# A change to a kernel

A Trainium2 kernel in Tile. Each change is traced through the code before it is run; then its result is given, and at the end why.

## The inputs

From the reference program:

~~~python
D_MODEL = 1024
BATCH = 1
SEQ = 512
DEPTH = 2
N_META = 16
CHUNK = 128
PAD = (-N_META) % CHUNK
RET_HEADS = 4
RET_DK = 48
RET_DV = 96
RET_QK = RET_HEADS * RET_DK
RET_W = RET_HEADS * RET_DV
POOL_WINDOWS = (2, 4, 8, 16)
POOL_GROUP = 64
POOL_W = len(POOL_WINDOWS) * POOL_GROUP
FOX_HEADS = 6
FOX_DH = 64
FOX_W = FOX_HEADS * FOX_DH
D_MIX = RET_W + POOL_W + FOX_W
IN_SPLITS = (RET_QK, RET_QK, RET_W, RET_W, POOL_W, FOX_W, FOX_W, FOX_W, FOX_HEADS)
D_IN = sum(IN_SPLITS)
D_FF = -(-8 * D_MODEL // (3 * 256)) * 256
ROPE_BASE = 10000.0
LN_EPS = 1e-5
NEG_INF = -1e30
ALPHA = (2.0 * DEPTH) ** 0.25
BETA = (8.0 * DEPTH) ** -0.25
kernel_name = 'hymba_style_retention_pool_fox_deepnorm'
_drawn_inputs = setup_inputs
def setup_inputs(seed: int = 0) -> dict:
    key = jax.random.key(seed)
    ks = jax.random.split(key, 20)
    f32 = jnp.float32
    x = jax.random.normal(ks[0], (BATCH, SEQ, D_MODEL), f32)
    meta = jax.random.normal(ks[1], (N_META, D_MODEL), f32)
    ln_emb_g = 1.0 + 0.01 * jax.random.normal(ks[2], (D_MODEL,), f32)
    ln_emb_b = 0.01 * jax.random.normal(ks[3], (D_MODEL,), f32)
    w_in = jax.random.normal(ks[4], (DEPTH, D_MODEL, D_IN), f32) * D_MODEL ** -0.5
    b_f = jax.random.uniform(ks[5], (DEPTH, FOX_HEADS), f32, 1.0, 4.0)
    ret_gn_g = 1.0 + 0.01 * jax.random.normal(ks[6], (DEPTH, RET_W), f32)
    pool_w = jax.random.normal(ks[7], (DEPTH, len(POOL_WINDOWS), POOL_GROUP, POOL_GROUP), f32) * POOL_GROUP ** -0.5
    pool_scale = 1.0 + 0.1 * jax.random.normal(ks[8], (DEPTH, POOL_W), f32)
    w_out = jax.random.normal(ks[9], (DEPTH, D_MIX, D_MODEL), f32) * (D_MIX ** -0.5) * BETA
    ln1_g = 1.0 + 0.01 * jax.random.normal(ks[10], (DEPTH, D_MODEL), f32)
    ln1_b = 0.01 * jax.random.normal(ks[11], (DEPTH, D_MODEL), f32)
    w_ffn1 = jax.random.normal(ks[12], (DEPTH, D_MODEL, D_FF), f32) * D_MODEL ** -0.5
    w_ffn3 = jax.random.normal(ks[13], (DEPTH, D_MODEL, D_FF), f32) * D_MODEL ** -0.5
    w_ffn2 = jax.random.normal(ks[14], (DEPTH, D_FF, D_MODEL), f32) * (D_FF ** -0.5) * BETA
    ln2_g = 1.0 + 0.01 * jax.random.normal(ks[15], (DEPTH, D_MODEL), f32)
    ln2_b = 0.01 * jax.random.normal(ks[16], (DEPTH, D_MODEL), f32)
    return {'x': x, 'meta': meta, 'ln_emb_g': ln_emb_g, 'ln_emb_b': ln_emb_b,
            'w_in': w_in, 'b_f': b_f, 'ret_gn_g': ret_gn_g, 'pool_w': pool_w,
            'pool_scale': pool_scale, 'w_out': w_out, 'ln1_g': ln1_g, 'ln1_b': ln1_b,
            'w_ffn1': w_ffn1, 'w_ffn3': w_ffn3, 'w_ffn2': w_ffn2,
            'ln2_g': ln2_g, 'ln2_b': ln2_b}
def setup_inputs(seed=0):
    import zlib
    import numpy as np
    out = dict(_drawn_inputs(seed))
    spreads = {}
    factors = {'ln_emb_g': 5.024,
     'ln_emb_b': 5.38,
     'ret_gn_g': 8.0,
     'ln1_g': 3.896,
     'ln1_b': 3.778,
     'ln2_g': 3.724,
     'ln2_b': 3.998}
    for name, (base, spread) in spreads.items():
        noise = np.random.default_rng([zlib.crc32(name.encode()), seed]).standard_normal(out[name].shape)
        drawn = base * np.exp(spread * noise) if base else spread * noise
        out[name] = __import__('jax').numpy.asarray(drawn.astype(out[name].dtype))
    for name, factor in factors.items():
        out[name] = (out[name] * factor).astype(out[name].dtype)
    return out
~~~

## The kernel

This version passes the check below. Parts that the changes do not touch are left out, as marked.

~~~python
from contextlib import ExitStack
import numpy as np
import concourse.bass as bass
import concourse.tile as tile
from concourse import mybir
from concourse._compat import with_exitstack
F32 = mybir.dt.float32
F32R = mybir.dt.float32r
BF16 = mybir.dt.bfloat16
AF = mybir.ActivationFunctionType
ALU = mybir.AluOpType
AX = mybir.AxisListType
PSUM = bass.MemoryType.PSUM
P = 128
D = 1024
KD = D // P
SEQ = 512
NM = 16
T = SEQ + NM
DFF = 2816
KF = DFF // P
KH = KF // 2
HEAD = 3
DEPTH = 2
ALPHA = (2.0 * DEPTH) ** 0.25
EPS = 1e-5
NA, NB = 272, 256
CH = [(0, 16), (16, 144), (144, 272), (272, 400), (400, 528)]
N_IN = 21
PV_L = 40
LAG = dict(T=16.0, g2=3.0, y2=2.0, q=1.5, kb=4.25, fb=3.21, q_1=1.5, kb_1=5.0, fb_1=3.45, rot=8.62, vt=2.86, kt=3.84, kv=1.23, kvo=2.5, rs=2.5, ro=6.35, rp=0.69, f=12.8, a=5.62, b=0.77, v0=9.72, k=3.2, s=0.99, p=2.78, pt=1.24, mt=2.77, u=5.1, rm=3.74, pm=3.74, mx=3.25, y=0.8, st=2.25, ap=2.42, g=2.1, ga=8.46, gn=6.42, gt=21.89, gs=0.33, gs2=0.86, gl=2.0, w=10.8, rot_1=10.43, vt_1=1.2, kt_1=6.88, kv_1=0.74, kvo_1=1.6, rs_1=2.81, ro_1=7.28, rp_1=0.48, f_1=11.9, k_1=1.95, s_1=1.7, p_1=2.78, pt_1=1.16, mt_1=2.85, u_1=6.42, rm_1=3.0, pm_1=3.72, mx_1=3.17, y_m0A=0.8, y2_m0A=2.0, st_m0A=3.75, ap_m0A=2.42, y_m0B=1.6, y2_m0B=2.5, st_m0B=2.2, ap_m0B=2.42, y_f0A=0.8, y2_f0A=2.0, st_f0A=3.75, ap_f0A=2.42, y_f0B=1.6, y2_f0B=2.5, st_f0B=3.52, ap_f0B=2.42, y_m1A=0.8, y2_m1A=2.0, st_m1A=3.75, ap_m1A=2.42, y_m1B=1.6, y2_m1B=2.5, st_m1B=2.2, ap_m1B=3.15)
CFG = dict(h0=2, h1=1, h2=0, h3=2, h4=1, h5=2, h6=1, h7=2, g0=2, g1=1, g2=0, g3=0, g4=0, g5=2, g6=2, g7=1, p0=1, p1=0, p2=0, p3=0, p4=0, p5=0, p6=0, p7=0, q0=0, q1=1, q2=0, q3=1, q4=0, q5=1, q6=0, q7=1, pw=2, a3=7, a4=5, e1=7, e2=7, ws=1, wf=0, i0=2, i1=0, i2=0, i3=2, o0=1, o1=1, o2=0, o3=1, o4=1, o5=0, o6=1, o7=1, n0=0, n1=0, n2=1, n3=1, s1=1, s2=0, s3=0, s4=0, s5=1, s6=0, s7=0, t1=1, t2=0, t3=0, t4=1, t5=0, t6=0, t7=0)
# ... lines 33 to 35 left out
class Piece:
    __slots__ = ("fn", "cost", "deps", "prio", "opens", "end")
    def __init__(self, fn, cost, deps, prio):
        self.fn, self.cost, self.deps, self.prio, self.end = fn, cost, deps, prio, None
        self.opens = []
    def holds(self, tag, n, *until):
        self.opens.append((tag, n, until or (self,)))
# ... lines 43 to 46 left out
    def add(self, fn, cost=0.0, deps=(), prio=None):
        self.n += 1
        p = Piece(fn, cost, [d for d in (d if isinstance(d, tuple) else (d, 0.0) for d in deps) if d[0] is not None],
                  (5 if prio is None else prio, self.n))
        self.open.append(p)
        return p
    def fits(self, p):
        for tag, n, _ in p.opens:
# ... lines 55 to 82 left out
def hymba_kernel(ctx: ExitStack, tc: tile.TileContext, d: dict, out: bass.AP):
# ... lines 84 to 86 left out
    xp = ctx.enter_context(tc.tile_pool(name="xp", bufs=1))
    yp = ctx.enter_context(tc.tile_pool(name="yp", bufs=23))
    wp = ctx.enter_context(tc.tile_pool(name="wp", bufs=4))
    rp = ctx.enter_context(tc.tile_pool(name="rp", bufs=3))
    sp = ctx.enter_context(tc.tile_pool(name="sp", bufs=2))
    ps_acc = ctx.enter_context(tc.tile_pool(name="ps_acc", bufs=2, space=PSUM))
    ps_one = ctx.enter_context(tc.tile_pool(name="ps_one", bufs=4, space=PSUM))
    plan = Plan({"acc": 2, "s2": 1, "one": 3, "tmp": 7, "y": 23, "Q": 2})
    late = ctx.enter_context(ExitStack())
    ps_s2 = late.enter_context(tc.tile_pool(name="ps_s2", bufs=1, space=PSUM))
    marks = {}
    def acc():
        return ps_acc.tile([P, 512], F32, tag="acc", name="acc")
    def one():
        return ps_one.tile([P, 512], F32, tag="one", name="one")
    def s2():
        return ps_s2.tile([P, 1024], F32, tag="s2", name="s2")
    def yslot(n=NA):
        return yp.tile([P, NA], F32, tag="y", name="y")[:, :n]
    def sub_lo(eng, lo, full, hi):
        return eng.tensor_tensor(lo, full, hi.bitcast(F32), op=ALU.subtract)
    def cload(name, shape, pool=None):
        t = (pool or const).tile(list(shape), F32, name=f"c_{name}")
        nc.sync.dma_start(t, d[name])
        return t
    chunks = []
    raws, loaded = [], []
    users, wf = {}, {}
    def add_chunks(src, n_total, eng=None):
        ids = []
        for c0 in range(0, n_total, 1024):
            ids.append(len(chunks))
            chunks.append((src[:, c0:min(n_total, c0 + 1024)], min(1024, n_total - c0), eng))
# ... lines 120 to 127 stand in the diff
    split = tuple((c, min(cut, c + (256 if CFG["wf"] else 1024)), nc.vector) for c in range(0, cut, 256 if CFG["wf"] else 1024))
    split += ((cut, 1024, nc.gpsimd),) if cut < 1024 else ()
    def ensure(upto):
        while len(loaded) < len(chunks) and len(loaded) <= upto:
            fetch(len(loaded))
# ... lines 133 to 139 stand in the diff
                for c0, c1, e in eng if type(eng) is tuple else ((0, n, eng),) if eng else split:
# ... lines 141 to 165 stand in the diff
        win_u.append([add_chunks(d["w_in"][l, m], 1024, quarters if l == 0 and m < CFG["pw"] else (None, nc.gpsimd, nc.vector)[CFG[f"i{m}"]] if l and m < 4 else None)
                      for m in range(N_IN)])
        wout_u.append({h: [add_chunks(d["w_out"][l, m], 1024, nc.gpsimd if CFG[f"o{m}"] else nc.vector)
                           for m in range(KD)] for h in "AB"})
        w13_u.append([])
        for fs, cut in ((KH, slice(0, KH * P)), (KF, slice(KH * P, DFF))):
            for f in range(2 * KF)[len(w13_u[l]):2 * fs]:
                w13_u[l].append(add_chunks(d["w13"][l, f], 1024, f"S{1 + f % 2}" if f >= 2 * HEAD else
                                           nc.gpsimd if f < 4 and CFG[f"n{f}"] else nc.vector))
            if l < DEPTH - 1:
                w2_u.append([add_chunks(d["w2a"][m][:, cut], KH * P, nc.vector) for m in (*range(KD), KD - 2)[:8 + (fs == KF)]])
        if l == DEPTH - 1:
            w2_u.append([add_chunks(d["w2b"][k], 1024, nc.vector) for k in range(KF)])
    def mm3(ps, w, j, hi, lo, first, last):
        wh, wl = w[:, 0, j * P:(j + 1) * P], w[:, 1, j * P:(j + 1) * P]
        nc.tensor.matmul(ps, lhsT=wh, rhs=hi, start=first, stop=False)
        nc.tensor.matmul(ps, lhsT=wh, rhs=lo, start=False, stop=False)
        nc.tensor.matmul(ps, lhsT=wl, rhs=hi, start=False, stop=last)
    def unit(u, xs, ks, n, evac, ahead, prio, deps_k, k0=0):
        box = {}
        prev, first = None, None
        q = 2
        for i in range(0, len(ks), q):
            part = ks[i:i + q]
            def fn(i=i, part=part):
                if i == 0:
                    box["ps"] = acc()
                ps = box["ps"][:, :n]
                x = xs()
                for j, k in enumerate(part):
                    c = u[(k - k0) // 8]
                    ensure(c + ahead - (i == 0))
                    mm3(ps, loaded[c], (k - k0) % 8, x[k][0][:, :n] if n == x[k][0].shape[-1] else x[k][0][:, -n:],
                        x[k][1] if n == x[k][1].shape[-1] else x[k][1][:, -n:], i + j == 0, i + j == len(ks) - 1)
                if i + q >= len(ks):
                    evac(ps)
            deps = [dk for k in part for dk in deps_k(k)]
# ... lines 203 to 206 left out
            prev = plan.add(fn, 3 * len(part) * (0.0045 + n / 2400.0), deps, prio)
            first = first or prev
# ... lines 209 to 212 left out
    def stage(units, xs, ks, n_of, evac, deps_k, head=0, halves="AB", ahead=2, prio=9, k0=0):
        done = {}
# ... lines 215 to 233 left out
    xs_ = [xp.tile([P, KD, T], F32R, name=f"x{s}") for s in "hl"]
# ... lines 235 to 239 left out
    def affine_split(y, x, gc, bc, src=None):
# ... lines 241 to 244 left out
    class Norm:
        def __init__(self, half, n, hs, place, alpha=ALPHA):
            self.half, self.n, self.hs, self.seen, self.alpha = half, n, hs, [], alpha
            self.lag = {k: LAG.get(f"{k}_{place}{half}", LAG[k]) for k in ("y", "y2", "st", "ap")}
        def evac(self, m, ps):
            y, i = self.hs[self.half][m], len(self.seen)
            self.seen.append(y)
            if self.alpha == 1.0:
                nc.vector.tensor_tensor(y, y, ps, op=ALU.add)
            else:
                nc.vector.scalar_tensor_tensor(y, y, self.alpha, ps, op0=ALU.mult, op1=ALU.add)
            q = yslot(self.n)
            if i == 1:
                self.s = yslot(self.n)
            if i:
                (nc.gpsimd if CFG[f"s{i}"] else nc.vector).tensor_tensor(self.s, self.seen[0] if i == 1 else self.s, y, op=ALU.add)
            if i == KD - 1:
                nc.vector.tensor_tensor(q, y, y, op=ALU.mult)
            else:
                nc.scalar.activation(out=q, in_=y, func=AF.Square)
            if i == 0:
                self.q = q
            else:
                ins = (nc.gpsimd if CFG[f"t{i}"] else nc.vector).tensor_tensor(self.q, self.q, q, op=ALU.add)
                if i == KD - 1:
                    marks["sums"] = ins
# ... lines 271 to 303 left out
        def finish(self, dones, gcol, bcol, x, prio=2):
            done = dones[-1]
            nb = 3 if self.n == NA else 2
            s0 = plan.add(lambda: self.stats(0), 0.45 + 0.11 * nb, [(done, self.lag["y"])], prio)
            st = plan.add(lambda: self.stats(1), 0.11 * nb, [(done, self.lag["y2"]), s0], prio)
            s0.holds("one", 1, st)
            ap = plan.add(lambda: self.apply(gcol, bcol, x), 0.46, [(st, self.lag["st"])], prio)
            s0.holds("one", 1, ap)
            s0.holds("one", 1)
            st.holds("one", 1)
            st.holds("y", 1, ap)
            dones[0].holds("y", 1, st)
            dones[1].holds("y", 1, s0)
            for p in dones[1:]:
                p.holds("y", 1)
            return [s0, st, ap]
    def whole(x, half, n):
        hs = []
        for hi, lo in x[half]:
            o = hi.shape[-1] - n
            y = yslot(n)
            nc.gpsimd.tensor_tensor(y, hi[:, o:].bitcast(F32), lo[:, o:].bitcast(F32), op=ALU.add)
            hs.append(y)
        return hs
    xin = {}
    def embed_load(ap_, ids):
        for i in ids:
            b = xin[i] = xin["t", i // 3][:, i % 3, :]
            if i == 0:
                nc.sync.dma_start(b[:NM], d["meta"])
            else:
                nc.sync.dma_start(b, d["x"][(i - 1) * P:i * P, :])
    def embed(x):
        ready = {}
        def norm(c):
# ... lines 339 to 345 stand in the diff
            nc.vector.bn_aggr(mv[:np_], st[:np_])
            r = rstd_of(mv[:np_, 1:2], np_, 1, mv[:np_, 0:1] if on_act else None)
            if on_act:
                nc.gpsimd.tensor_tensor(r[:np_, 1:2], r[:np_, 1:2], r[:np_, 0:1], op=ALU.mult)
                marks["norm"] = nc.scalar.activation(out=b[:np_], in_=b[:np_], func=AF.Identity, scale=r[:np_, 0:1],
                                                    bias=r[:np_, 1:2])
            else:
                for j in range(2):
                    nc.vector.tensor_scalar(b[:np_, j * 512:(j + 1) * 512], b[:np_, j * 512:(j + 1) * 512],
                                            mv[:np_, 0:1], r[:np_, 0:1], op0=ALU.subtract, op1=ALU.mult)
        def turn(half, ids, m):
            off = CH[ids[0]][0]
            n = NA if half == "A" else NB
            if m == 0:
                x[half] = x_tiles(half, n)
            tp = one()
            for c in ids:
                s, e = CH[c]
                nc.tensor.transpose(tp[:, s - off:e - off], xin[c][:e - s, m * P:(m + 1) * P], ident[:e - s, :e - s])
            y = yslot(n)
            hi, lo = x[half][m]
            how = CFG["hg"[half == "B"] + str(m)]
            if how == 1:
                nc.scalar.activation(out=y, in_=tp[:, :n], func=AF.Identity, scale=pv[:, m:m + 1],
                                     bias=pv[:, 8 + m:9 + m])
            else:
                nc.vector.tensor_scalar(y, tp[:, :n], pv[:, m:m + 1], pv[:, 8 + m:9 + m], op0=ALU.mult, op1=ALU.add)
            if how:
                his[half, m] = nc.scalar.copy(hi, y)
            else:
                his[half, m] = nc.scalar.activation(out=hi, in_=tp[:, :n], func=AF.Identity, scale=pv[:, m:m + 1],
                                     bias=pv[:, 8 + m:9 + m])
            lows[half, m] = sub_lo(nc.gpsimd if CFG["pq"[half == "B"] + str(m)] else nc.vector, lo, y, hi)
# ... lines 379 to 382 left out
        prev = None
        for c in (0, 1, 2):
            prev = plan.add(lambda c=c: after((lambda: marks["eps"]) if c == 2 else None, norm, c), 0.0, [prev], 0)
        prev = plan.add(lambda: after(lambda: marks["norm"], ensure, 0), 0.0, [prev], 0)
        t = LAG["ga"]
        for half, ids, t, dt in (("A", (0, 1, 2), LAG["ga"], LAG["gs"]), ("B", (3, 4), LAG["gt"], LAG["gs2"])):
            for m in range(KD):
                at_ = plan.add(lambda: None, 0.0, [], 0)
                prev = ready[half, m] = plan.add(lambda half=half, ids=ids, m=m: turn(half, ids, m), 0.47,
                                                 [(at_, t + dt * m), prev], 1)
                if half == "A" and m in (CFG["e1"], CFG["e2"]):
                    prev = plan.add(lambda m=m: after(lambda: his["A", m], ensure, 1 + (m == CFG["e2"])), 0.0, [prev], 1)
            if half == "A":
                for c in (3, 4):
                    at_ = plan.add(lambda: None, 0.0, [], 0)
                    prev = plan.add(lambda c=c: after(lambda: lows["A", CFG[f"a{c}"]], norm, c), 0.0, [(at_, LAG["gn"]), prev], 1)
# ... lines 399 to 411 left out
    def mixing(l, x, ready, ap_):
        def lag(k):
            return LAG.get(f"{k}_{l}", LAG[k])
        last = l == DEPTH - 1
# ... lines 416 to 454 left out
        state = [ap_.tile([P, 2, 192], F32, tag=f"state{i}", name=f"state{i}") for i in range(2)]
# ... lines 456 to 464 left out
        def evac(key, half, ps):
            kind, i = key
            n = ps.shape[-1]
            s = h0[half] + (NA - n if half == "A" else 0)
            e = s + n
            if kind == "rot":
                raw = yslot(n)
                nc.scalar.copy(raw, ps)
                if i == "qA":
                    nc.vector.tensor_scalar(fl[:, s:e], ps[0:6], pv[0:6, c_bf:c_bf + 1], None, op0=ALU.add)
                sw = yslot(n)
                for a in range(4):
                    b = a ^ 1
                    nc.sync.dma_start(sw[32 * b:32 * b + 32], raw[32 * a:32 * a + 32])
                nc.gpsimd.tensor_tensor(raw, raw, C["r"][:, 0, s:e], op=ALU.mult)
                nc.vector.tensor_tensor(sw, sw, C["r"][:, 1, s:e], op=ALU.mult)
                nc.vector.tensor_tensor(qk[i][:, s:e], raw, sw, op=ALU.add)
            elif kind == "kf":
                if i == 2 and half == "A":
                    kb.append(ap_.tile([66, 2, T], F32R, tag="rcs", name="kb2"))
                for j in range(2):
                    r, o = 64 * j, 64 - 64 * j
                    hi = ka[r:r + 64, 2 * i + j, s:e]
                    nc.scalar.copy(hi, ps[r:r + 64])
                    sub_lo(nc.vector, ka[o:o + 64, 2 * i + j, s:e], ps[r:r + 64], hi)
                    nc.sync.dma_start(kb[i][0:64, j, s:e].bitcast(F32), hi.bitcast(F32))
            elif kind == "qf":
                nc.scalar.activation(out=qf[:, 2 * i, s:e], in_=ps[0:64], func=AF.Copy, scale=0.125)
                nc.vector.tensor_scalar(qf[:, 2 * i + 1, s:e], ps[64:128], 0.125, None, op0=ALU.mult)
            elif kind in ("vf", "vr"):
                v = vraw[kind, i, half] = yslot(n)
                (nc.scalar.copy if i % 2 else nc.vector.tensor_copy)(v, ps)
            elif kind == "u":
                (nc.scalar.copy if half == "A" else nc.vector.tensor_copy)(pu[i][:, NM + s:NM + e], ps)
            elif kind == "g":
                t = gate[half, i] = yslot(n)
                nc.scalar.activation(out=t, in_=ps, func=AF.Tanh, scale=0.5)
                nc.vector.scalar_tensor_tensor(t, t, 1.0, ps, op0=ALU.add, op1=ALU.mult)
        def v_turn(kind, c):
            cs, ce = CH[c]
# ... lines 505 to 540 left out
        def mix_write(c, src):
            half, o = mix_half(c, qoff)
            nt = CH[c][1] - CH[c][0]
            hi, lo = (t[:, :, o:o + nt] for t in mix[half, "f"])
            nc.scalar.copy(hi, src)
            sub_lo(nc.vector, lo, src, hi)
        def fox_q(c, i, slot):
            cs, ce = CH[c]
# ... lines 549 to 643 left out
        def ret_kv(c):
# ... lines 645 to 651 left out
            for j in range(2):
                for h in range(2):
# ... lines 654 to 658 left out
                    else:
                        nc.vector.scalar_tensor_tensor(dst, old[p0:p0 + 64, j, c0:c0 + 96], C["dec"][p0:p0 + 64, j:j + 1],
                                                       src, op0=ALU.mult, op1=ALU.add)
        def ret_score(c):
            cs, ce = CH[c]
# ... lines 664 to 678 left out
        def ret_out(c):
# ... lines 680 to 687 left out
            for h in range(4):
                nc.tensor.matmul(o[:n, 96 * h:96 * (h + 1)], lhsT=pt[:n, h % 2, h // 2, :n],
                                 rhs=vt["vr"][:n, c, 96 * h:96 * (h + 1)], start=(c == 0 and h == 0), stop=True,
                                 skip_group_check=True)
            st = sp.tile([P, 4, 6], F32, tag="gst", name="gst")
# ... lines 693 to 704 left out
        def ret_turn(c):
            cs, ce = CH[c]
# ... lines 707 to 713 left out
        def ret_mix(half):
            n = nq[half]
            s = qoff if half == "A" else NA
            for m in range(3):
                t = gate[half, m]
                hi, lo = mix[half, m]
# ... lines 720 to 723 left out
        def pool_sums(m):
# ... lines 725 to 734 left out
            for (p0, src), ww in zip(((0, b), (64, c)), ((2, 4), (8, 16))[m]):
                w, src = a[p0:p0 + 64], src[p0:p0 + 64]
# ... lines 737 to 742 left out
        def pool_mix(half):
            n = nq[half]
            s = NM + (qoff if half == "A" else NA)
            for m in range(2):
                ps = one()
                nc.tensor.matmul(ps[:, :n], lhsT=C["pw"][:, m, :], rhs=pu[m][:, s:s + n], start=True, stop=True)
                hi, lo = mix[half, 3 + m]
# ... lines 750 to 758 left out
        add = plan.add
# ... lines 760 to 791 left out
        fo = add(forget, 0.0, both(("rot", "qA")), 4)
# ... lines 793 to 800 left out
        def queries(c, i):
            slot = len(qps) % 2
# ... lines 803 to 805 left out
        if 0 in qch:
            prev = None
            for i in range(3):
# ... lines 809 to 811 left out
                first, prev = prev and first or a, a
# ... lines 813 to 839 left out
        hs = {}
        om = add(lambda: (hs.update({h: whole(x, h, nq[h]) for h in "AB"}), open_mix()), 0.0, w_end, 5)
        us_ = {m: add(lambda m=m: pool_sums(m), 0.0, both(("u", m)), 5) for m in range(2)}
        for m in range(2):
            us_[m].holds("tmp", 2)
        mready = {}
        for half in "AB":
            cs = [c for c in qch if hf[c] == half]
            pm = add(lambda half=half: pool_mix(half), 1.0, [(us_[0], lag("u")), (us_[1], lag("u")), om], 5)
            rm = add(lambda half=half: ret_mix(half), 0.0, [ret[c] for c in cs] + both(("g", 0), ("g", 1), ("g", 2)) + [om], 5)
            for i in range(3):
                U[("g", i), half].holds("y", 1, rm)
            for k in range(KD):
                mready[half, k] = ((rm, lag("rm") + 1.0 * k) if k < 3 else (pm, lag("pm")) if k < 5
                                   else (mixes[cs[-1]], lag("mx")))
            mready[half, "f"] = [(mixes[c], lag("mx")) for c in cs]
        xn, nready, keep = {}, {}, {}
        ks = [5, 6, 7, 3, 4, 0, 1, 2]
        prevw = w_end
        for half in "AB":
            norm = Norm(half, nq[half], hs, f"m{l}")
            done = stage(list(zip(wout_u[l][half], range(KD))), lambda h: [mix[h, k] for k in range(KD)], ks,
                         lambda h, key: nq[h], lambda m, half, ps, norm=norm: norm.evac(m, ps),
                         lambda h, key, k: [mready[h, k]] + mready[h, "f"] + list(prevw), halves=half)
            prevw = [done[KD - 1, half]]
            ap = norm.finish([done[m, half] for m in range(KD)], base, base + 8, xn)
            keep[half] = [Piece(None, 0.0, [], 0) for _ in range(2)]
            for p in keep[half]:
                om.holds("y", KD // 2, p)
            for k in range(KD):
                nready[half, k] = (ap[-1], norm.lag["ap"] + 0.85 * k)
        plan.run(ap)
        return xn, nready, hs, keep
# ... lines 873 to 955 stand in the diff
        def evac(key, half, ps):
            f, w = key
            n = ps.shape[-1]
            if w == 0:
                s = sa[half, f] = slot(n)
                nc.scalar.activation(out=s, in_=ps, func=AF.Silu)
            else:
                s = sa.pop((half, f))
                put(f, half, s, ps)
        us = list(zip(w13_u[l], [(f, w) for f in range(HEAD) for w in range(2)]))
        return us, evac
    def ffn_mid(l, x, ready, n_of, gp, hs, keep):
# ... lines 968 to 986 stand in the diff
        room(range(KH))
        us, evac = ffn_hidden(l, yslot, put)
        done = stage(us, lambda half: x[half], list(range(KD)), lambda h, key: n_of[h], evac,
                     lambda half, key, k: [ready[half, k]], head=4)
# ... lines 991 to 997 stand in the diff
        norm = {h: Norm(h, n_of[h], hs, f"f{l}", 1.0) for h in "AB"}
        def evac2(m, half, ps):
            y = hs[half][m]
            nc.vector.scalar_tensor_tensor(y, y, ALPHA, ps, op0=ALU.mult, op1=ALU.add)
# ... lines 1002 to 1008 stand in the diff
            for part, halves in ((us[:6], "AB"), (us[6:7], "A"), (us[7:8], "AB"), (us[8:], "B")) if i else ((us, "AB"),):
# ... lines 1010 to 1016 stand in the diff
            ap = norm[half].finish([dn[m, half] for m in (range(KD) if half == "A" else (0, 1, 2, 3, 4, 5, 7, 6))], base + 16, base + 24, xn)
            ap.append(plan.add(lambda half=half: free(keep[half]), 0.0, [ap[-1]], 0))
            for k in range(KD):
                nready[half, k] = (ap[-2], norm[half].lag["ap"] + 0.85 * k)
        plan.run(ap)
# ... lines 1022 to 1042 stand in the diff
            for j in range(4):
                nc.tensor.transpose(tp[:, j * P:(j + 1) * P], hw[half][4 * q + j][:, b * P:(b + 1) * P], ident)
            for j in range(2):
                t = ht[b + 2 * (half == "B"), 2 * q + j] = yslot(256)
                nc.scalar.activation(out=t, in_=tp[:, 256 * j:256 * (j + 1)], func=AF.Copy, scale=ALPHA)
        w0_end = plan.add(lambda: None, 0.0, [last[KF - 1]], 9)
        for i, half in enumerate("AB"):
            w0 = plan.add(lambda: None, 0.0, [last[5 + 6 * i]], 5)
            p = w0
            for q in range(2):
                for b in range(2):
                    p = plan.add(lambda half=half, b=b, q=q: turn(half, b, q), 0.46, [p, (w0, 0.0 if b + q == 0 else LAG["w"])], 5)
                    p.holds("y", 2, w0_end)
                plan.add(lambda half=half, q=q: free(keep[half][q:q + 1]), 0.0, [p], 0)
        plan.run()
        late.close()
        ps_end = late.enter_context(tc.tile_pool(name="ps_end", bufs=2, space=PSUM))
        banks = [one(), one(), one(), one()]
        banks += [ps_end.tile([P, 512], F32, tag="end", name="end") for _ in range(2)]
# ... lines 1062 to 1075 stand in the diff
        def part(b, k, q, first, last_, c0=0, c1=512):
            hi, lo = (t[:, b * P:(b + 1) * P] for t in gt[k])
            ps = banks[2 * b + q][:, c0:c1]
            wh, wl = (loaded[w2_u[-1][k][0]][:, i, 512 * q + c0:512 * q + c1] for i in range(2))
            nc.tensor.matmul(ps, lhsT=hi, rhs=wh, start=first, stop=False)
            nc.tensor.matmul(ps, lhsT=hi, rhs=wl, start=False, stop=False)
            nc.tensor.matmul(ps, lhsT=lo, rhs=wh, start=False, stop=last_)
        for k in range(3):
            split(k)
        KT = 4
        for k in range(KF - KT):
            ensure(w2_u[-1][k][0] + 2)
            split(k + 3)
            for b in range(4):
                for q in range(2):
                    part(b, k, q, k == 0, False)
        ensure(len(chunks))
        split(KF - 1)
        gb = []
# ... lines 1095 to 1101 stand in the diff
                part(b, k, q, False, k == KF - 1, 0, 256 if cut else 512)
            for j in range(2):
                t = ht[b, 2 * q + j]
                nc.vector.tensor_tensor(t, t, banks[2 * b + q][:, 256 * j:256 * (j + 1)], op=ALU.add)
                if cut and j == 1:
                    rest = one()
                    for k in range(KF - KT, KF):
                        w = loaded[w2_u[-1][k][0]]
                        hi, lo = (t[:, 3 * P:4 * P] for t in gt[k])
                        for i, (x_, v) in enumerate(((hi, 0), (hi, 1), (lo, 0))):
                            nc.tensor.matmul(rest[:, :256], lhsT=x_, rhs=w[:, v, 768:1024],
                                             start=(k == KF - KT and i == 0), stop=(k == KF - 1 and i == 2))
                    nc.vector.tensor_tensor(t, t, rest[:, :256], op=ALU.add)
                nc.vector.bn_stats(st[:, 2 * q + j, :], t)
        def apply(b, mv, r):
            for j in range(4):
                t, c = ht[b, j], slice(256 * j, 256 * (j + 1))
                o = fo[j // 2][:, 256 * (j % 2):256 * (j % 2 + 1)] if b == 3 else t
                if b == 2 and j == 0:
                    nc.scalar.activation(out=t, in_=t, func=AF.Identity, scale=r[:, 0:1], bias=r[:, 1:2])
                    nc.gpsimd.tensor_tensor(t, t, gb[0][:, c], op=ALU.mult)
                else:
                    nc.vector.scalar_tensor_tensor(t, t, mv[:, 0:1], gb[0][:, c], op0=ALU.subtract, op1=ALU.mult)
                    if b < 3 or j < 2:
# ... lines 1126 to 1128 left out
                else:
                    nc.vector.scalar_tensor_tensor(o, t, r[:, 0:1], gb[1][:, c], op0=ALU.mult, op1=ALU.add)
                if b < 3:
                    nc.sync.dma_start(out[b * P:(b + 1) * P, c], t)
                elif j != 2:
                    nc.sync.dma_start(out[b * P:, 512:] if j == 3 else out[b * P:, c], fo[1] if j == 3 else o)
        late_ = None
        for b in range(4):
            st = sp.tile([P, 4, 6], F32, tag="gst", name="fst")
# ... lines 1138 to 1149 left out
    with tc.tile_pool(name="at0", bufs=1) as ap_:
# ... lines 1151 to 1167 left out
        ready = {k: (p, LAG["gl"]) for k, p in rd.items()}
# ... lines 1169 to 1171 left out
        x, ready, hs, keep = mixing(0, x, ready, ap_)
    with tc.tile_pool(name="g0", bufs=1) as gp:
        x, ready = ffn_mid(0, x, ready, full, gp, hs, keep)
    with tc.tile_pool(name="at1", bufs=1) as ap_:
        load_consts(1, ap_)
        x, ready, hs, keep = mixing(1, x, ready, ap_)
    with tc.tile_pool(name="g1", bufs=1) as gp:
# ... lines 1179 to 1235 left out
def _layout(inp):
# ... lines 1237 to 1250 left out
    def put(c, v):
# ... lines 1252 to 1285 left out
~~~

## The check

Each version is built for the chip and then run in the instruction-level simulator with its race detector on. The run must end, and the outputs must be finite and agree with the reference within bounds. A version can fail by a data race, a semaphore race, a deadlock, NaN or inf, wrong values, a read of memory that it has not written, or a refusal by the build. The simulator fills memory that was never written with NaN and refuses most reads of bytes that still belong to an earlier tile. Tile gives a tile its slot at its first write; tiles of one tag take their slots in the order in which the code first writes them, while other ready work may be reordered; a deadlock over slots is found when the kernel is built. The race detector takes semaphore waits and drains, with what follows from them, as order. Queue order serves between TensorE's matmuls and transposes, except in the row-tile case below; on another engine it does not order a compute instruction's write after an earlier compute instruction's read, whatever the distance. It also counts as data races, when nothing orders them, two engines on one PSUM bank and 32-partition quadrant, reads included; two matmuls from different row tiles of one tiling mode into one bank and quadrant; and two Pool instructions in which different Q7 cores both read or both write the same 16 partitions, the cores being counted from each operand's start partition. A wait on an engine's compute instruction covers its earlier compute instructions. Most reads of SBUF or PSUM bytes last written under another tensor's name are refused, padding included.

## Change 1, to the kernel above

~~~diff
--- before.py
+++ after.py
@@ -120,8 +120,9 @@
         return ids
     def fetch(upto):
         while len(raws) < min(len(chunks), upto + 1):
-            src, n, _ = chunks[len(raws)]
-            raw = rp.tile([P, 1024], F32, tag="raw", name="raw")
+            src, n, eng = chunks[len(raws)]
+            raw = (wf["pool"].tile([P, 1024], F32, tag="raw1", name="raw", bufs=1) if eng == "S1" else
+                   rp.tile([P, 1024], F32, tag="raw", name="raw"))
             marks["raw"] = nc.sync.dma_start(raw[:, :n], src)
             raws.append(raw)
     cut = 1024 - 256 * CFG["ws"]
@@ -133,7 +134,8 @@
             raw, (_, n, eng) = raws[len(loaded)], chunks[len(loaded)]
             w = wp.tile([P, 2, 1024], F32R, tag="w", name="w")
             if eng == "S2":
-                loaded.append(sums_of(raws[len(loaded) - 1], raw, loaded[-1], w))
+                c = len(loaded)
+                loaded.append(sums_of(raws[c - 1], raw, loaded[-1], w, chunks[c - 1][0], chunks[c][0]))
                 continue
             nc.scalar.copy(w[:, 0, :n], raw[:, :n])
             if eng != "S1":
@@ -141,25 +143,29 @@
                     with tc.issue_after(marks["sums"].ins) if "sums" in marks and e is nc.vector else ExitStack():
                         sub_lo(e, w[:, 1, c0:c1], raw[:, c0:c1], w[:, 0, c0:c1])
             loaded.append(w)
-    def sums_of(a1, a2, w1, w2):
+    def sums_of(a1, a2, w1, w2, src1, src2):
         a, b = slice(0, 512), slice(512, 1024)
-        raw = {i: wf["pool"].tile([P, 512], F32, tag="sr", name="sr", bufs=3) for i in (2, 1, 4)}
-        s = {i: wf["pool"].tile([P, 2, 512], F32R, tag="S", name="S", bufs=4) for i in (2, 1, 4)}
+        r1 = wf["pool"].tile([P, 512], F32, tag="s1", name="s1", bufs=2)
+        nc.sync.dma_start(r1, src2[:, a])
+        nc.gpsimd.dma_start(r1, src2[:, b], accum_op=ALU.add)
+        nc.gpsimd.dma_start(a2[:, a], src1[:, a], accum_op=ALU.add)
+        r2, r4 = (wf["pool"].tile([P, 512], F32, tag="sr", name="sr", bufs=2) for i in range(2))
+        s1, s2 = (wf["pool"].tile([P, 2, 512], F32R, tag="S", name="S", bufs=3) for i in range(2))
+        s4 = wf["pool"].tile([P, 2, 512], F32R, tag="S4", name="S4", bufs=2)
         v = nc.vector
-        v.tensor_tensor(raw[1], a2[:, a], a2[:, b], op=ALU.add)
-        v.tensor_tensor(raw[2], raw[1], a1[:, a], op=ALU.add)
-        v.tensor_tensor(raw[4], raw[2], a1[:, b], op=ALU.add)
-        v.tensor_tensor(a2[:, a], a2[:, a], a1[:, a], op=ALU.add)
-        for i in (2, 1):
-            nc.scalar.copy(s[i][:, 0], raw[i])
+        sub_lo(v, w1[:, 1, a], a1[:, a], w1[:, 0, a])
+        nc.scalar.copy(s1[:, 0], r1)
+        v.tensor_tensor(r2, r1, a1[:, a], op=ALU.add)
+        sub_lo(v, s1[:, 1], r1, s1[:, 0])
+        nc.scalar.copy(s2[:, 0], r2)
+        v.tensor_tensor(r4, r2, a1[:, b], op=ALU.add)
+        sub_lo(v, s2[:, 1], r2, s2[:, 0])
         nc.scalar.copy(w2[:, 0], a2)
-        nc.scalar.copy(s[4][:, 0], raw[4])
-        sub_lo(v, w1[:, 1], a1, w1[:, 0])
-        for i in (2, 1):
-            sub_lo(v, s[i][:, 1], raw[i], s[i][:, 0])
+        sub_lo(v, w1[:, 1, b], a1[:, b], w1[:, 0, b])
         sub_lo(v, w2[:, 1], a2, w2[:, 0])
-        sub_lo(nc.gpsimd, s[4][:, 1], raw[4], s[4][:, 0])
-        return dict(A11=w1[:, :, a], A12=w1[:, :, b], s1=s[1], s2=s[2], s3=w2[:, :, a], A22=w2[:, :, b], s4=s[4])
+        nc.scalar.copy(s4[:, 0], r4)
+        sub_lo(v, s4[:, 1], r4, s4[:, 0])
+        return dict(A11=w1[:, :, a], A12=w1[:, :, b], s1=s1, s2=s2, s3=w2[:, :, a], A22=w2[:, :, b], s4=s4)
     quarters = tuple((c, c + 256, nc.gpsimd) for c in range(0, 1024, 256))
     win_u, wout_u, w13_u, w2_u = [], [], [], []
     for l in range(DEPTH):
@@ -339,7 +345,7 @@
             np_ = CH[c][1] - CH[c][0]
             b = xin[c]
             on_act = c in (0, 1, 3)
-            st = sp.tile([P, 2, 6], F32, tag="est", name="est")
+            st = sp.tile([P, 4, 6], F32, tag="gst", name="est")[:, 0:2]
             mv = sp.tile([P, 2], F32, tag="emv", name="emv")
             for j in range(2):
                 nc.vector.bn_stats(st[:np_, j, :], b[:np_, j * 512:(j + 1) * 512])
@@ -873,83 +879,106 @@
     def free(ps):
         for p in ps:
             p.end = plan.t
-    def factors(k, n, hs, Th, Tl):
+    def factors(k, n, hs, o, Th, Tl):
         def second(k):
             a, b = hs["A"][k], hs["B"][k]
             w = a.shape[-1] - n
             return ([(a[:, n:], 0, w)] if w else []) + [(b[:, :n - w], w, n)]
-        b11, b21, o = hs["A"][k][:, :n], hs["A"][k + 4][:, :n], [yslot(n) for _ in range(4)]
+        b11, b21, t = hs["A"][k][:, :n], hs["A"][k + 4][:, :n], [yslot(n) for _ in range(4)]
         v = nc.vector
         for p, c0, c1 in second(k):
-            v.tensor_tensor(o[1][:, c0:c1], b11[:, c0:c1], p, op=ALU.subtract)
+            v.tensor_tensor(t[0][:, c0:c1], b11[:, c0:c1], p, op=ALU.subtract)
         for p, c0, c1 in second(k + 4):
-            v.scalar_tensor_tensor(o[0][:, c0:c1], o[1][:, c0:c1], -1.0, p, op0=ALU.mult, op1=ALU.subtract)
+            v.scalar_tensor_tensor(t[1][:, c0:c1], t[0][:, c0:c1], -1.0, p, op0=ALU.mult, op1=ALU.subtract)
         for (p, c0, c1), (q, _, _) in zip(second(k), second(k + 4)):
-            v.tensor_tensor(o[2][:, c0:c1], q, p, op=ALU.subtract)
-        v.scalar_tensor_tensor(o[3], o[0], -1.0, b21, op0=ALU.mult, op1=ALU.subtract)
-        for i in range(4):
-            nc.scalar.copy(Th[:, k, i], o[i])
-            sub_lo(v if i % 2 else nc.gpsimd, Tl[:, k, i], o[i], Th[:, k, i])
-    PRODUCTS = (("A11", "B11", 0), ("s2", "T2", 1), ("s1", "T1", 2), ("s3", "T3", 1), ("A12", "B21", 0), ("A22", "T4", 1),
-                ("s4", "B22", 2))
+            v.tensor_tensor(t[2][:, c0:c1], q, p, op=ALU.subtract)
+        v.scalar_tensor_tensor(t[3], t[1], -1.0, b21, op0=ALU.mult, op1=ALU.subtract)
+        for i in range(3):
+            nc.scalar.copy(Th[:, k, i], t[i])
+            sub_lo(v, Tl[:, k, i], t[i], Th[:, k, i])
+        def fourth():
+            hi, lo = (x[:, k, o + n:o + 2 * n] for x in xs_)
+            nc.scalar.copy(hi, t[3])
+            sub_lo(v, lo, t[3], hi)
+        return fourth
+    def sums_of_x(n, hs, o, Th, Tl, units, ready):
+        later = {}
+        def make(k):
+            later[k] = factors(k, n, hs, o, Th, Tl)
+        ps = [plan.add(lambda k=k: make(k), 0.0, [units[k], ready], 5) for k in range(4)]
+        end = plan.add(lambda: [later[k]() for k in range(4)], 0.0, ps + [units[-1]], 5)
+        for p in ps:
+            p.holds("y", 1, end)
+        ps[0].holds("y", 2, ps[-1])
+        return [(ps[-1], LAG["T"]), end]
+    PRODUCTS = dict(P1=("A11", "B11", 0), P5=("s1", "T1", 1), P6=("s2", "T2", 0), P7=("s3", "T3", 0), P2=("A12", "B21", 2),
+                    P4=("A22", "T4", 0), P3=("s4", "B22", 1))
     def fast(l, fs, o, n, Th, Tl, slot, home, gated, deps, prev):
         x = {}
         for j, nm in enumerate(("B11", "B22")):
             x[nm] = [tuple(t[:, k + 4 * j, o + n * j:o + n * (j + 1)] for t in xs_) for k in range(4)]
         x["B21"] = [tuple(t[:, k + 4, o:o + n] for t in xs_) for k in range(4)]
-        for j, nm in enumerate(("T2", "T1", "T3", "T4")):
-            x[nm] = [(Th[:, k, j], Tl[:, k, j]) for k in range(4)]
-        last = {}
+        x["T4"] = [tuple(t[:, k, o + n:o + 2 * n] for t in xs_) for k in range(4)]
+        for j in range(3):
+            x[f"T{j + 1}"] = [(Th[:, k, j], Tl[:, k, j]) for k in range(4)]
+        last, pieces = {}, {}
         v = nc.vector
+        state = {f: {} for f in fs}
+        def evac(f, pn):
+            t = state[f]
+            a, c, e = (t[j][:, :n] if j in t else None for j in range(3))
+            if pn == "P1":
+                t["p1"], t["u3"] = home(f)
+                nc.scalar.copy(t["p1"], a)
+            elif pn == "P6":
+                t["u2"] = slot(n)
+                nc.scalar.copy(t["u2"], a)
+            elif pn == "P2":
+                v.tensor_tensor(t["p1"], t["p1"], e, op=ALU.add)
+                nc.scalar.activation(out=t["p1"], in_=t["p1"], func=AF.Silu)
+            elif pn == "P7":
+                nc.scalar.copy(t["u3"], a)
+                v.tensor_tensor(t["u3"], t["u3"], c, op=ALU.add)
+            elif pn == "P4":
+                v.scalar_tensor_tensor(t["p1"], t["p1"], -1.0, a, op0=ALU.mult, op1=ALU.mult)
+                gated(f, 0, t["p1"])
+            elif pn == "P3":
+                v.tensor_tensor(t["u2"], t["u2"], c, op=ALU.add)
+                nc.scalar.activation(out=t["u2"], in_=t["u2"], func=AF.Silu)
+                v.scalar_tensor_tensor(t["u3"], t["u2"], -1.0, t["u3"], op0=ALU.mult, op1=ALU.mult)
+                gated(f, 1, t["u3"])
+        seq = []
         for f in fs:
+            seq += [(f, "P1"), (f, "P5"), (f - 1, "P4"), (f, "P6")]
+            seq += [(f, "P2"), (f - 1, "P3"), (f, "P7")] if f < fs[-1] else [(f - 1, "P3"), (f, "P7"), (f, "P2"), (f, "P4"), (f, "P3")]
+        seq = [q for q in seq if q[0] in fs]
+        for f, pn in seq:
+            wn, xn_, j = PRODUCTS[pn]
             cs = [w13_u[l][2 * f + i][0] for i in range(2)]
-            bank, t = {}, {}
-            first = None
-            def evac(i, f=f, bank=bank, t=t):
-                a, b, c = (bank[j][:, :n] if j in bank else None for j in range(3))
-                if i == 0:
-                    t["p1"], t["u3"] = home(f)
-                    nc.scalar.copy(t["p1"], a)
-                elif i == 1:
-                    t["u2"] = slot(n)
-                    v.tensor_tensor(t["u2"], t["p1"], b, op=ALU.add)
-                elif i == 3:
-                    u = t["u3"]
-                    v.tensor_tensor(u, t["p1"], b, op=ALU.add)
-                    v.tensor_tensor(u, u, c, op=ALU.add)
-                elif i == 4:
-                    t["s"] = slot(n)
-                    nc.scalar.activation(out=t["s"], in_=a, func=AF.Silu)
-                elif i == 5:
-                    v.tensor_tensor(t["p1"], t["p1"], b, op=ALU.add)
-                    gated(f, 0, t["s"], t["p1"])
-                elif i == 6:
-                    v.tensor_tensor(t["u2"], t["u2"], c, op=ALU.add)
-                    nc.scalar.activation(out=t["u2"], in_=t["u2"], func=AF.Silu)
-                    gated(f, 1, t["u2"], t["u3"])
-            for i, (wn, xn_, j) in enumerate(PRODUCTS):
-                def fn(i=i, wn=wn, xn_=xn_, j=j, cs=cs, bank=bank, evac=evac):
-                    fresh = j not in bank
-                    if fresh:
-                        bank[j] = one() if j else acc()
-                    ensure(cs[1] + (i > 0) + (i > 1))
-                    ps = bank[j][:, :n]
-                    wh, wl = (loaded[cs[1]][wn][:, j] for j in range(2))
-                    for k in range(4):
-                        hi, lo = x[xn_][k]
-                        w = slice(k * P, (k + 1) * P)
-                        for q, (a, b) in enumerate(((wh, hi), (wh, lo), (wl, hi))):
-                            nc.tensor.matmul(ps, lhsT=a[:, w], rhs=b, start=fresh and k == 0 and q == 0,
-                                             stop=k == 3 and q == 2, skip_group_check=True)
-                    evac(i)
-                ds = [prev] + [p for c in cs for p in users.get(c - 4, [])] + (list(deps) if f == fs[0] else [])
-                prev = plan.add(fn, 12 * (0.0045 + n / 2400.0), ds, 9)
-                for c in cs:
-                    users.setdefault(c, []).append(prev)
-                first = first or prev
-            first.holds("acc", 1, prev)
-            first.holds("one", 2, prev)
-            last[f] = prev
+            def fn(f=f, pn=pn, wn=wn, xn_=xn_, j=j, cs=cs):
+                fresh = j not in state[f]
+                if fresh:
+                    state[f][j] = one() if j else acc()
+                if pn in ("P6", "P2"):
+                    ensure(cs[1] + 1 + (pn == "P2"))
+                ps = state[f][j][:, :n]
+                wh, wl = (loaded[cs[1]][wn][:, i] for i in range(2))
+                for k in range(4):
+                    hi, lo = x[xn_][k]
+                    w = slice(k * P, (k + 1) * P)
+                    for q, (a, b) in enumerate(((wh, hi), (wh, lo), (wl, hi))):
+                        nc.tensor.matmul(ps, lhsT=a[:, w], rhs=b, start=fresh and k == 0 and q == 0,
+                                         stop=k == 3 and q == 2, skip_group_check=True)
+                evac(f, pn)
+            ds = [prev] + [p for c in cs for p in users.get(c - 4, [])] + (list(deps) if f == fs[0] else [])
+            prev = pieces[f, pn] = plan.add(fn, 12 * (0.0045 + n / 2400.0), ds, 9)
+            for c in cs:
+                users.setdefault(c, []).append(prev)
+        for f in fs:
+            pieces[f, "P1"].holds("acc", 1, pieces[f, "P4"])
+            pieces[f, "P5"].holds("one", 1, pieces[f, "P3"])
+            pieces[f, "P2"].holds("one", 1)
+            last[f] = pieces[f, "P3"]
         return last
     def ffn_hidden(l, slot, put):
         sa = {}
@@ -968,19 +997,18 @@
         base = 16 + l * PV_L
         N = T // 2
         wf["pool"] = gp
-        Th = gp.tile([P, 4, 4, N], F32R, name="Th")
-        Tl = gp.tile([P, 4, 4, N], F32R, name="Tl")
+        Th = gp.tile([P, 4, 3, N], F32R, name="Th")
+        Tl = gp.tile([P, 4, 3, N], F32R, name="Tl")
         gt = {}
         def split(f, c0, c1, t):
             hi, lo = (g[:, c0:c1] for g in gt[f])
             nc.scalar.copy(hi, t)
-            sub_lo(nc.gpsimd if f >= HEAD else nc.vector, lo, t, hi)
+            sub_lo(nc.vector, lo, t, hi)
         def put(f, half, s, ps):
             nc.vector.tensor_tensor(s, s, ps, op=ALU.mult)
             split(f, *((0, NA) if half == "A" else (NA, T)), s)
-        def gated(f, j, s, u):
-            nc.vector.scalar_tensor_tensor(u, s, -1.0, u, op0=ALU.mult, op1=ALU.mult)
-            split(f, N * j, N * (j + 1), u)
+        def gated(f, j, g):
+            split(f, N * j, N * (j + 1), g)
         def room(fs):
             for f in fs:
                 gt[f] = [gp.tile([P, T], F32R, tag=f"g{f % KH}{s}", name=f"g{f}{s}") for s in "hl"]
@@ -991,7 +1019,7 @@
         for f in range(HEAD):
             for h in "AB":
                 done[(f, 0), h].holds("y", 1, done[(f, 1), h])
-        sums = [plan.add(lambda k=k: factors(k, N, hs, Th, Tl), 0.0, [ready["A", KD - 1][0], ready["B", KD - 1][0]], 5) for k in range(4)]
+        deps = sums_of_x(N, hs, 0, Th, Tl, [done[u, "B"] for _, u in us], ready["B", KD - 1][0])
         gdone = {f: [(done[(f, 1), h], LAG["g"]) for h in "AB"] for f in range(HEAD)}
         prev = done[us[-1][1], "B"]
         dn = {}
@@ -1002,7 +1030,7 @@
         for i, fs in enumerate((range(KH), range(KH, KF))):
             if i:
                 prev = plan.add(lambda: room(range(KH, KF)), 0.0, end, 9)
-            last = fast(l, fs[0 if i else HEAD:], 0, N, Th, Tl, yslot, lambda f: (yslot(N), yslot(N)), gated, [(sums[-1], LAG["T"])], prev)
+            last = fast(l, fs[0 if i else HEAD:], 0, N, Th, Tl, yslot, lambda f: (yslot(N), yslot(N)), gated, deps, prev)
             gdone.update({f: [(p, LAG["g2"])] for f, p in last.items()})
             end = [last[fs[-1]]]
             us = list(zip(w2_u[i], (*range(KD), KD - 2)))
@@ -1010,7 +1038,7 @@
                 dn.update(stage(part, lambda half, fs=fs: {f: tuple(g[:, :NA] if half == "A" else g[:, NA:] for g in gt[f]) for f in fs},
                                 list(fs), lambda h, key: n_of[h],
                                 lambda m, half, ps, i=i: norm[half].evac(m, ps) if i else evac2(m, half, ps),
-                                lambda half, key, k, end=end: gdone[k] + end, halves=halves, ahead=1, k0=fs[0]))
+                                lambda half, key, k, end=end: gdone[k] + end, halves=halves, ahead=1 if i else 2, k0=fs[0]))
             end = [dn[us[-1][1], h] for h in "AB"]
         xn, nready = {}, {}
         for half in "AB":
@@ -1022,21 +1050,20 @@
         return xn, nready
     def ffn_last(l, x, ready, gp, hw, keep):
         wf["pool"] = gp
-        Th = gp.tile([P, 4, 4, NB], F32R, tag="Th", name="Th")
-        Tl = gp.tile([P, 4, 4, NB], F32R, tag="Tl", name="Tl")
+        Th = gp.tile([P, 4, 3, NB], F32R, tag="Th", name="Th")
+        Tl = gp.tile([P, 4, 3, NB], F32R, tag="Tl", name="Tl")
         g = [gp.tile([P, 2 * NB], F32, name=f"g{f}") for f in range(KF)]
-        def sa(n):
-            return gp.tile([P, NB], F32, tag="sa", name="sa", bufs=4)
         def put(f, half, s, ps):
             c = NB * (half == "B")
             nc.vector.tensor_tensor(g[f][:, c:c + NB], s, ps, op=ALU.mult)
-        def gated(f, j, s, u):
-            nc.vector.scalar_tensor_tensor(u, s, -1.0, u, op0=ALU.mult, op1=ALU.mult)
-        us, evac = ffn_hidden(l, sa, put)
+        us, evac = ffn_hidden(l, yslot, put)
         done = stage(us, lambda half: x[half], list(range(KD)), lambda h, key: NB, evac,
                      lambda half, key, k: [ready[half, k]], head=4)
-        sums = [plan.add(lambda k=k: factors(k, NB, hw, Th, Tl), 0.0, [ready["A", KD - 1][0], ready["B", KD - 1][0]], 5) for k in range(4)]
-        last = fast(l, range(HEAD, KF), NM, NB, Th, Tl, sa, lambda f: (g[f][:, :NB], g[f][:, NB:]), gated, [(sums[-1], LAG["T"])], done[us[-1][1], "B"])
+        for f in range(HEAD):
+            for h in "AB":
+                done[(f, 0), h].holds("y", 1, done[(f, 1), h])
+        deps = sums_of_x(NB, hw, NM, Th, Tl, [done[u, "B"] for _, u in us], ready["B", KD - 1][0])
+        last = fast(l, range(HEAD, KF), NM, NB, Th, Tl, yslot, lambda f: (g[f][:, :NB], g[f][:, NB:]), lambda f, j, g: None, deps, done[us[-1][1], "B"])
         ht = {}
         def turn(half, b, q):
             tp = one()
@@ -1062,14 +1089,14 @@
         banks += [acc(), acc()]
         gt, spare = [], []
         def split(k):
-            if k < 4:
-                t = gp.tile([P, 2, 512], F32R, tag="S", name="gs", bufs=4)
+            if k < 3:
+                t = gp.tile([P, 2, 512], F32R, tag="S", name="gs", bufs=3)
             else:
-                if k == 4:
+                if k == 3:
                     for x_ in "hl":
-                        t = gp.tile([P, 4, 2, 512], F32R, tag=f"T{x_}", name=f"gT{x_}")
-                        spare.extend(t[:, i] for i in range(4))
-                t = spare[(k - 4) % 8]
+                        t = gp.tile([P, 3, 2, 512], F32R, tag=f"T{x_}", name=f"gT{x_}")
+                        spare.extend(t[:, i] for i in range(3))
+                t = spare[(k - 3) % 6]
             nc.scalar.copy(t[:, 0], g[k])
             sub_lo(nc.vector, t[:, 1], g[k], t[:, 0])
             gt.append((t[:, 0], t[:, 1]))
@@ -1095,7 +1122,7 @@
         for j in range(2):
             gb.append(rp.tile([P, D], F32, tag="raw", name="gb"))
             nc.sync.dma_start(gb[j], d["gb"][:, j, :])
-        fo = [gp.tile([P, 512], F32, tag="sr", name="fo", bufs=3) for _ in range(2)]
+        fo = [gp.tile([P, 512], F32, tag="sr", name="fo", bufs=2) for _ in range(2)]
         def sums(b, st, q):
             cut = (b, q) == (3, 1)
             for k in range(KF - KT, KF):
~~~

### Trace

1. The diff in order.
- `fetch`: S1 chunks go to a new tag `raw1` (1 slot) in `wf["pool"]`.
- `ensure`/`sums_of`: DRAM sources are passed in. Sums are partly made by accumulating DMAs. Tags become `s1` (2), `sr` (2), `S` (3), `S4` (2).
- `norm`: `est` becomes a view of a `gst` tile.
- `factors`/`sums_of_x`: three factors stay in Th/Tl, and T4 goes into `xs_`. New y holds.
- `fast`: products are interleaved across f, with new banks and evacuations.
- `ffn_mid`: Th/Tl shrink, `gated` takes the product, and `ahead` becomes 2 for the first w2 group.
- `ffn_last`: `sa` becomes `yslot`. The `gs` ring has 3+6 entries, and `fo` uses `sr` with 2.

2. Do the accumulating DMAs sit on a legal engine, and are they ordered? `nc.gpsimd.dma_start(r1, src2[:, b], accum_op=ALU.add)` is on the Pool queue. The Trainium skill's DMA page allows per-element accumulate there only. It also warns that an accumulate must wait for an earlier DMA's semaphore. Each accumulate writes a tile that an earlier DMA wrote, `r1` or `a2`, so Tile sees a same-tile dependency and emits that wait. Source and destination are both fp32 [128, 512], and each destination element is named once. Closed.

3. Are the sums unchanged? With `src2` = (A21 | A22), r1 = A21+A22, the old raw[1]. r2 = r1+A11, r4 = r2+A12, and a2's first half gains A11 from `src1`. The old code formed exactly these. `nc.scalar.copy(w2[:, 0], a2)` follows the accumulate in the code and reads the tile it wrote. The split of w1 into halves a and b covers all 1024 columns.

4. Is the product algebra kept? Bank 0 starts with P1 (`fresh`), and p1 is copied from it. P6 then gives P1+P6, copied to u2. P7 gives P1+P6+P7, and u3 is that plus bank 1, which holds only P5 at that point. P4 then completes bank 0 to P1+P6+P7+P4. P3 adds to bank 1, so u2 becomes P1+P6+P5+P3. Bank 2 holds P2, and p1+P2 goes through Silu. The old code ended with p1 + (P6+P7+P4), gated by Silu(P1+P2), and with Silu(P1+P6+P5+P3) times P1+P6+P7+P5. Both agree, and the factor -1.0 remains.
T1 and T2 swapped places in `t`: `t[0]` is the old o[1] = T1 and `t[1]` the old o[0] = T2. `x[f"T{j + 1}"]` indexes accordingly, and `t[3]` uses `t[1]`.

5. Does the interleaving keep each f in order? With fs = 3..10, the first trip is P1(3), P5(3), P6(3), P2(3), P7(3). A middle trip f is P1, P5, P4(f-1), P6, P2, P3(f-1), P7. The last is P1(10), P5(10), P4(9), P6(10), P3(9), P7(10), P2(10), P4(10), P3(10). For every f, P7 precedes P4 and P3, and P2 precedes P4. Each PSUM bank belongs to one f. Within a bank only the first matmul has start, so bits are not cleared midway. Reads between accumulations are ordered by Tile, and the PSUM page permits a synchronised read of a partial sum.

6. Are PSUM slots enough? acc: P1(f) opens while f-1 still holds its own until P4(f-1). That is two of 2, since f-2 ended at P4(f-2). one: P5(f-1), P5(f) and P2(f) make three, inside plan's 3 and the pool's 4. A transpose in `turn` could take the fourth. The P2 bank is freed by its own evacuation, so nothing circular arises.

7. Is `loaded[cs[1]]` present at the first P1, now that P1 no longer calls `ensure`? The head stage's last unit uses chunk 5 of w13. With ahead 2 its later parts call ensure(5+2), which is chunk 7, the cs[1] of f = 3. For the second group the last w2 unit has chunks c0, c1. Parts i = 8 and 10 call ensure(c1+2), which is the S2 chunk, because `ahead=1 if i else 2` gives 2 for i = 0. Later trips are served by P6 (+1) and P2 (+2). The `ahead` change closes what the removed `ensure` opened.

8. Do the weight slots cycle? At P6(f) w1(f+1) takes the place of w1(f-1), whose readers P1 and P2 are past. At P2(f) w2(f+1) replaces w2(f-1), read by P7(f-1) and P4(f-1), both earlier. `S`: s1(f+1) takes the third slot and s2(f+1) takes s1(f)'s, read by P5(f) already. `raw1`: a1(f)'s readers were all issued in its own `sums_of`.
In the w2 group, two chunks per unit and ahead 2 make c0, c1 and the next pair: four, equal to wp's 4. The unit ordering inside `stage` is left out; with A and B of a unit adjacent this fits.

9. `S4` with 2 slots is the suspicious one. At P2(f) s4(f+1) is written in the code before P3(f-1), which still reads s4(f-1); s4(f) fills the other slot. Can this lock? The s4 copy waits on P3(f-1)'s matmuls. These need s4(f-1), B22 and the earlier read of bank 1 by P7(f-1), none of which comes after the copy. P2(f), ahead on TensorE, needs w1(f) and a free bank, not s4(f+1). The copy and its subtraction can be scheduled behind other ready work, so no cycle arises.

10. Is T4 in `xs_` safe? It overwrites columns o+n..o+2n of k = 0..3. `fast` reads B11 (first columns, k 0..3), B21 and B22 (k 4..7), so B12 is read only by the head units. `end` depends on `units[-1]`, the last head unit of half B, and Tile orders the write after those reads. Columns reach 528 in both cases (0+2·264, 16+2·256), inside T. `factors` reads the y tiles, not these bytes.

11. y slots: hs takes 16 of 23. At ps[2] the holds are 16 + 2 + 3 + 1 for the one Silu tile = 22. ps[3] fits once (1,1) ends. Physically `t[0]` and `t[2]` are released by their own splits, which do not need `t[3]`'s slot, while `t[3]` stays for `fourth`. In `fast` at most p1, u3, u2 of two f's, 6 ≤ 7. In `ffn_last` two u2 plus at most 20 gives 22.

12. The `gs` ring: k = 0..2 in S, then spare[(k-3)%6]. At loop k, split(k+3) reuses the entry of k-3, whose matmuls are issued. At the end k = 18..21 use entries 3, 4, 5, 0, distinct. Th [4,3,256] and [3,2,512] are both 12288 bytes. `fo` takes two of `sr`'s 2.

13. Space in g0, per partition: xs_ 33792, y 25024, w 32768, raw 12288, Th/Tl 25344, g 46464, S 12288, S4 8192, sr, s1 and raw1 12288. The sum is 208448 of about 212,800, leaving about 4,400 for const and sp, which are left out in part. The old total was 206656, so growth is 1792. `ident` is about 512 bytes, `pv` about 384, and the sp tiles seen are under a few hundred, so it plausibly fits. g1 shrinks by 2048. The `gst` view has the same shape as the other `gst` tiles and `st[:np_]` reads only the two rows written.

14. Operand check: every new VectorE instruction has at most one PSUM input, and no GpSimd instruction touches PSUM. `wf["pool"]` is set before any S1 chunk, since mixing prefetches only the first w13 chunks.

15. Weighing: no fault follows from the printed lines. The riskiest new access is the T4 write into `xs_`, closed by `ps + [units[-1]]`; next is the `S4` slot, closed by step 9. The residual doubts are SBUF space in g0 and the unseen order inside `stage`. The forecast is a pass.

Verdict before the run: it passes the check (chance of passing: 80 in 100).

### Result

The version passed the check. It also gave the right result on a Trainium2 chip.

## Why change 1 passed

A near version read memory that it had not written, or went out of bounds:

~~~text
RuntimeError: Attempt to read data for sbuf tensor est_148 (id: 43) accessed memory that's partially uninitialized
~~~

From that version to this one:

~~~diff
--- before.py
+++ after.py
@@ -346,5 +346,5 @@
             b = xin[c]
             on_act = c in (0, 1, 3)
-            st = sp.tile([P, 4, 6], F32, tag="gst", name="est")
+            st = sp.tile([P, 4, 6], F32, tag="gst", name="est")[:, 0:2]
             mv = sp.tile([P, 2], F32, tag="emv", name="emv")
             for j in range(2):
~~~

The kernel holds because every row of the statistics tile that is read has been written. The change drops the `est` tag and draws the embedding statistics from the larger `gst` shape, `[P, 4, 6]`. The loop `for j in range(2)` still runs `bn_stats` into rows 0 and 1 only, 48 of the tile's 96 bytes per partition. The suffix `[:, 0:2]` cuts `st` to those two rows, so `nc.vector.bn_aggr(mv[:np_], st[:np_])` aggregates only what was written.

The near version lacks that suffix. Its `st[:np_]` spans four rows, two of them never written. The simulator stopped on `est_148` with "partially uninitialized"; the message does not name the instruction, but `norm` is printed whole, and this `bn_aggr` is its only read of the tile. In the kernel before the change the tile itself was `[P, 2, 6]`, so its shape gave the same protection.

The deciding rule, no read of unwritten memory, is the checker's and the message states it; the row counts come from the code. What the near version would compute on a chip is not run.

The trace in hindsight. The forecast was right. Step 13 decided it: "`st[:np_]` reads only the two rows written", which holds because the view has two rows and the loop two trips. The same sentence's "The `gst` view has the same shape as the other `gst` tiles" is true of the tile, `[P, 4, 6]`, and false of the view, whose shape is `[P, 2, 6]`.

Step 8 is false in "`raw1`: a1(f)'s readers were all issued in its own `sums_of`": `nc.scalar.copy(w[:, 0, :n], raw[:, :n])` in `ensure` reads a1 as well, earlier.

The space sum, 208448 bytes, recounts correctly, and so does the growth of 1792. The pass settles its open doubt about the constants, the unit order in `stage` (step 8) and the `S4` slot (step 9) for the build and simulator. The `stage` order, the space left for constants and step 14's "mixing prefetches only the first w13 chunks" rested on left-out lines.

To carry over. When a small tile is moved onto a larger tile's tag and shape, compare the rows its loop writes with the extent its consumer reads; a whole-tile slice then silently grows with the shape.
